# A change to a kernel

A Trainium2 kernel in raw Bass. Each change is traced through the code before it is run; then its result is given, and at the end why.

## The inputs

From the reference program:

~~~python
D_MODEL = 2048
BATCH = 1
SEQ = 256
DEPTH = 1
HEAD_DIM = 128
N_SB_HEADS = 8
N_NSA_HEADS = 8
N_NSA_KV = 2
NSA_GROUP = N_NSA_HEADS // N_NSA_KV
SB_WIDTH = N_SB_HEADS * HEAD_DIM
NSA_WIDTH = N_NSA_HEADS * HEAD_DIM
KV_WIDTH = N_NSA_KV * HEAD_DIM
MIX_WIDTH = SB_WIDTH + NSA_WIDTH
N_GATES = 3 * N_NSA_HEADS
IN_SPLITS = (SB_WIDTH, SB_WIDTH, SB_WIDTH, NSA_WIDTH, KV_WIDTH, KV_WIDTH, KV_WIDTH, KV_WIDTH, KV_WIDTH, KV_WIDTH, N_GATES)
IN_COLS = sum(IN_SPLITS)
Q_BLOCK = 128
CMP_BLOCK = 32
CMP_STRIDE = 16
CMP_HIDDEN = 256
SEL_BLOCK = 64
N_SELECT = 16
SEL_Q_CHUNK = 32
WINDOW = 512
N_BUCKETS = 32
MAX_DISTANCE = 128
PEER_HEADS = 8
PEER_N_KEYS = 128
PEER_N_EXPERTS = PEER_N_KEYS * PEER_N_KEYS
PEER_D_KEY = 256
PEER_TOPK = 16
PEER_TOKEN_CHUNK = 128
EPS = 1e-6
NEG = -1e30
BIG = 1e30
kernel_name = 'hybrid_sb_nsa_peer_layer'
_drawn_inputs = setup_inputs
def setup_inputs(seed: int = 0) -> dict:
    key = jax.random.key(seed)
    ks = jax.random.split(key, 19)
    f32 = jnp.float32
    L = DEPTH
    def nrm(k, shape, scale):
        return jax.random.normal(k, shape, f32) * scale
    def gain(k, shape):
        return 1.0 + 0.02 * jax.random.normal(k, shape, f32)
    return {
        'x': nrm(ks[0], (BATCH, SEQ, D_MODEL), 1.0),
        'norm1_g': gain(ks[1], (L, D_MODEL)),
        'w_in': nrm(ks[2], (L, D_MODEL, IN_COLS), D_MODEL ** -0.5),
        'cmp_pe': nrm(ks[3], (L, CMP_BLOCK, HEAD_DIM), 0.2),
        'cmp_k_w1': nrm(ks[4], (L, CMP_BLOCK * HEAD_DIM, CMP_HIDDEN), (CMP_BLOCK * HEAD_DIM) ** -0.5),
        'cmp_k_w2': nrm(ks[5], (L, CMP_HIDDEN, HEAD_DIM), CMP_HIDDEN ** -0.5),
        'cmp_v_w1': nrm(ks[6], (L, CMP_BLOCK * HEAD_DIM, CMP_HIDDEN), (CMP_BLOCK * HEAD_DIM) ** -0.5),
        'cmp_v_w2': nrm(ks[7], (L, CMP_HIDDEN, HEAD_DIM), CMP_HIDDEN ** -0.5),
        'q_norm_g': gain(ks[8], (L, HEAD_DIM)),
        'k_norm_g': gain(ks[9], (L, HEAD_DIM)),
        'rel_bias_table': nrm(ks[10], (N_BUCKETS, N_NSA_HEADS), 0.5),
        'sb_out_g': gain(ks[11], (L, SB_WIDTH)),
        'nsa_out_g': gain(ks[12], (L, NSA_WIDTH)),
        'w_out': nrm(ks[13], (L, MIX_WIDTH, D_MODEL), MIX_WIDTH ** -0.5),
        'norm2_g': gain(ks[14], (L, D_MODEL)),
        'peer_w_query': nrm(ks[15], (L, D_MODEL, PEER_HEADS * PEER_D_KEY), D_MODEL ** -0.5),
        'peer_sub_keys': nrm(ks[16], (L, PEER_HEADS, 2, PEER_N_KEYS, PEER_D_KEY // 2), (PEER_D_KEY // 2) ** -0.5),
        'peer_expert_u': nrm(ks[17], (L, PEER_N_EXPERTS, D_MODEL), D_MODEL ** -0.5),
        'peer_expert_v': nrm(ks[18], (L, PEER_N_EXPERTS, D_MODEL), 0.5),
    }
def setup_inputs(seed=0):
    import zlib
    import numpy as np
    out = dict(_drawn_inputs(seed))
    spreads = {}
    factors = {'q_norm_g': 3.388,
     'k_norm_g': 3.317,
     'sb_out_g': 28.928,
     'nsa_out_g': 29.453,
     'norm2_g': 16.037}
    for name, (base, spread) in spreads.items():
        noise = np.random.default_rng([zlib.crc32(name.encode()), seed]).standard_normal(out[name].shape)
        drawn = base * np.exp(spread * noise) if base else spread * noise
        out[name] = jnp.asarray(drawn.astype(out[name].dtype))
    for name, factor in factors.items():
        out[name] = (out[name] * factor).astype(out[name].dtype)
    return out
~~~

## The kernel

This version passes the check below. Parts that the changes do not touch are left out, as marked.

~~~python
from contextlib import ExitStack
import numpy as np
import concourse.bass as bass
from concourse import mybir
ALU = mybir.AluOpType
ACT = mybir.ActivationFunctionType
F32 = mybir.dt.float32
F32R = mybir.dt.float32r
U32 = mybir.dt.uint32
AX_X = mybir.AxisListType.X
P = 128
T = 256
D = 2048
TT = T // P
KC = D // P
HD = 128
NH = 8
NG = 2
GROUP = NH // NG
IN_COLS = 5656
EPS = 1e-6
NEG = -1e30
SCALE = HD ** -0.5
CMP_BLOCK, CMP_STRIDE, CMP_HIDDEN = 32, 16, 256
NC = (T - CMP_BLOCK) // CMP_STRIDE + 1
# ... lines 26 to 30 left out
COL_QSB, COL_KSB, COL_VSB, COL_Q = 0, 1024, 2048, 3072
COL_KCMP, COL_VCMP, COL_KSLC, COL_VSLC, COL_KWIN, COL_VWIN, COL_GATE = 4096, 4352, 4608, 4864, 5120, 5376, 5632
N_GATES = IN_COLS - COL_GATE
G_NORM1, G_NORM2, G_MIX, G_Q, G_K, G_PE = 0, 16, 32, 48, 49, 50
G_ALL = G_PE + CMP_BLOCK
RAW = 4
SPLIT = 2
STEP = 1024
CHUNK = 512
W_IN_CHUNKS = COL_GATE // CHUNK
STEPS_PER_CHUNK = D * CHUNK // P // STEP
TAIL_STEPS = 2
TAIL_K = KC // TAIL_STEPS
W_CHUNKS = D // CHUNK
CMP_STEPS = 2 * CMP_BLOCK * HD * CMP_HIDDEN // P // STEP
# ... lines 46 to 52 left out
RAW_CMP = RAW_IN + W_IN_CHUNKS * STEPS_PER_CHUNK
RAW_OUT = RAW_CMP + CMP_STEPS
RAW_QUERY = RAW_OUT + W_CHUNKS * STEPS_PER_CHUNK
RAW_U = RAW_QUERY + W_CHUNKS * STEPS_PER_CHUNK
RAW_V = RAW_U + E_STEPS
SP_IN = 0
SP_TAIL = SP_IN + W_IN_CHUNKS * STEPS_PER_CHUNK
SP_OUT = SP_TAIL + TAIL_STEPS
SP_QUERY = SP_OUT + W_CHUNKS * STEPS_PER_CHUNK
SP_U = SP_QUERY + W_CHUNKS * STEPS_PER_CHUNK
SP_V = SP_U + U_UNITS
CH_IN, CH_TAIL, CH_OUT = 0, W_IN_CHUNKS, W_IN_CHUNKS + 1
CH_QUERY = CH_OUT + W_CHUNKS
BIAS_W = 512
BESIDE = 3
BESIDE_STEPS = BESIDE * STEPS_PER_CHUNK
FIRST_BESIDE = W_IN_CHUNKS - BESIDE
ROUNDS = 2 * NH // 2
NE_T = NE // P
# ... lines 72 to 85 left out
def layer(nc, x, norm1_g, w_in, cmp_pe, cmp_k_w1, cmp_k_w2, cmp_v_w1, cmp_v_w2, q_norm_g, k_norm_g,
          rel_bias_table, sb_out_g, nsa_out_g, w_out, norm2_g, peer_w_query, peer_sub_keys,
          peer_expert_u, peer_expert_v, onehot, out):
    with ExitStack() as ctx:
# ... lines 90 to 92 left out
        def sem(name):
            if name not in sems:
                sems[name] = ctx.enter_context(nc.semaphore(name))
            return sems[name]
        x1_dram = nc.dram_tensor("x1_dram", [T, D], F32, kind="Internal").ap()
        bias_dram = nc.dram_tensor("bias_dram", [NH, P, BIAS_W + 1], F32, kind="Internal").ap()
        big = sb("big", [P, NE_T * T])
        raw = sb("raw", [P, RAW, STEP])
        split_hi = sb("split_hi", [P, SPLIT, STEP], F32R)
        split_lo = sb("split_lo", [P, SPLIT, STEP], F32R)
        ht = sb("ht", [P, KC, 2 * T], F32R)
        ident = sb("ident", [P, P])
# ... lines 105 to 112 left out
        ps = ctx.enter_context(nc.psum_tensor("ps", [P, 8, 512], F32))
        psf = ps[:, :, :].rearrange("p b n -> p (b n)")
# ... lines 115 to 119 left out
        ssq = tiny(8)
        x1_ssq = tiny(TT * W_CHUNKS)
        rstd = tiny(8)
        gates = tiny(TT * N_GATES)
        nssq = tiny(24)
        nrstd = tiny(24)
# ... lines 126 to 134 left out
        krstd = tiny(2)
# ... lines 136 to 142 left out
        X = part(TT * D).rearrange("p (t d) -> p t d", t=TT)
        A_PROJ = TT * D
        PROJ = part(TT * IN_COLS).rearrange("p (t n) -> p t n", t=TT)
        MIX = part(TT * D).rearrange("p (t d) -> p t d", t=TT)
        A_XN = A_PROJ + TT * IN_COLS + TT * D
        XN = part(TT * D).rearrange("p (t d) -> p t d", t=TT)
# ... lines 149 to 156 left out
        A_QT = at_big[0]
        QT = part(NH * T).rearrange("p (h n) -> p h n", h=NH)
        KT = part(2 * NG * T).rearrange("p (b g n) -> p b g n", b=2, g=NG)
        KVC = part(2 * NG * T).rearrange("p (b g n) -> p b g n", b=2, g=NG)
        W2S = part(512).rearrange("p (w n) -> p w n", w=4)
        neg_tri, neg_ones, before = part(P), part(P), part(P)
        cmp_p = KVC.rearrange("p b g n -> p (b g n)")[:, 0:16 * NC]
        SQ = big[:, A_QT:A_QT + 2048]
        SQK = big[:, A_QT + 2048:A_QT + 3072]
        gain_rows = MIX[:, 0, 1536:1536 + P]
        HG = big[:, A_XN:A_XN + 512].rearrange("p (v n) -> p v n", v=2)
        HGT = big[:, A_XN + 512:A_XN + 768].rearrange("p (w n) -> p w n", w=4)
# ... lines 169 to 174 stand in the diff
        tail_raw = MIX[:, 1, BIAS_W:BIAS_W + KC * N_GATES]
        ROWB = MIX[0:NH, 0, 0:BIAS_W]
        TABLE = MIX[0:N_BUCKETS, 0, 1024:1024 + NH]
        ONEHOT = MIX[0:N_BUCKETS, 1, 0:BIAS_W]
        Q = big[:, A_PROJ:A_PROJ + TT * D].rearrange("p (t d) -> p t d", t=TT)
# ... lines 180 to 183 left out
        S = part(4096).rearrange("p (t w n) -> p t w n", t=TT, w=HP)
# ... lines 185 to 210 left out
        raw_loaded = [sem(f"raw_loaded{i}") for i in range(RAW)]
        hi_done, split_done, split_free = sem("hi_done"), sem("split_done"), sem("split_free")
        acc_free = sem("acc_free")
# ... lines 214 to 219 stand in the diff
        @block.sync
        def _(sp):
            def load(slot, src, shape=None):
# ... lines 223 to 225 left out
                sp.dma_start(dst, src).then_inc(raw_loaded[slot], 16)
# ... lines 227 to 231 left out
            for t in range(TT):
                sp.dma_start(X[:, t, :], x_rows[:, t, :]).then_inc(sem(f"x_loaded{t}"), 16)
            for src, row, n in ((norm1_g[0], G_NORM1, 16), (norm2_g[0], G_NORM2, 16), (sb_out_g[0], G_MIX, 8),
                                (nsa_out_g[0], G_MIX + 8, 8), (q_norm_g[0], G_Q, 1), (k_norm_g[0], G_K, 1)):
                sp.dma_start(gain_rows[row:row + n, :], src.rearrange("(a n) -> a n", n=P)).then_inc(sem("gains_loaded"), 16)
# ... lines 237 to 239 left out
            sp.dma_start(W_TAIL, win_k[:, :, COL_GATE:IN_COLS]).then_inc(sem("tail_loaded"), 16)
# ... lines 241 to 245 left out
            for s in range(CMP_STEPS):
                if s < RAW:
                    sp.wait_ge(split_done, SP_TAIL - RAW + s + 1)
# ... lines 249 to 253 left out
            for s in range(RAW):
                sp.wait_ge(cmp_used, CMP_STEPS - RAW + s + 1)
                load(s, wout_k[:, 2 * s:2 * s + 2, 0:CHUNK], (2, CHUNK))
            for s in range(RAW, STEPS_PER_CHUNK):
                sp.wait_ge(split_done, SP_OUT + s - RAW + 1)
# ... lines 259 to 283 left out
            with sp.Fori(1, NE_T // 2) as pair:
                i = pair * 2
                for s in range(RAW):
                    sp.wait_ge(split_done, i * 2 + s - RAW + SP_V + 1)
# ... lines 288 to 296 left out
        def _(pool):
            made = sem("constants")
            pool.memset(ident[:], 0.0).then_inc(made, 1)
# ... lines 300 to 314 left out
            def power(n, v):
                pool.wait_ge(sem("mean_square"), n)
                pool.tensor_tensor(v, v, minus_half[0:v.shape[0], 0:v.shape[1]], ALU.pow).then_inc(sem("inverse_rms"), 1)
            power(1, rstd[:, 0:TT])
            pool.wait_ge(sem("rows_turned"), 1)
            pool.memset(MIX[:, :, 1024:2048], 0.0).then_inc(sem("nsa_cleared"), 1)
            pool.wait_ge(sem("bias_rows"), 1)
# ... lines 322 to 334 stand in the diff
        def _(act):
            act_step = sem("act_step")
            steps = [0]
            def link(ins):
                steps[0] += 1
                ins.then_inc(act_step, 1)
                act.wait_ge(act_step, steps[0])
            def loaded_at(slot, uses):
                act.wait_ge(raw_loaded[slot], 16 * uses)
            def hi_steps(uses0, n0, a, b):
                for s in range(a, b):
                    loaded_at(s % RAW, uses0 + (s // RAW + 1))
                    act.wait_ge(split_free, n0 + s + 1)
                    act.activation(split_hi[:, s % SPLIT, :], raw[:, s % RAW, :], ACT.Copy).then_inc(hi_done, 1)
# ... lines 349 to 375 stand in the diff
            act.preload_act_table_set("natural_log_exp_and_others")
            for n in range(BESIDE_STEPS):
                g = FIRST_BESIDE * STEPS_PER_CHUNK + n
                if n >= SPLIT:
                    loaded(act, g % RAW, RAW_IN + g)
                    act.wait_ge(split_free, SP_IN + g + 1)
                    act.activation(split_hi[:, g % SPLIT, :], raw[:, g % RAW, :], ACT.Copy).then_inc(hi_done, 1)
                b = n // 12
                if n % 12 == 1:
                    act.wait_ge(sem("sb_turned"), b + 1)
                    act.activation(QKT[:, :, 0:T], ps[:, 4:8, 0:T], ACT.Copy, scale=SCALE).then_inc(sem("sb_q"), 1)
                if n % 12 == 4:
                    act.wait_ge(sem("sb_z"), b + 1)
                    link(act.activation(T1, ps[:, 4:8, 0:384], ACT.Abs))
                    act.activation(T1f, T1f, ACT.Exp, scale=-1.0).then_inc(sem("sb_exp_abs"), 1)
# ... lines 391 to 393 left out
                if n % 12 == 9:
                    act.wait_ge(sem("sb_cumsum"), b + 1)
                    act.activation(T1, ps[:, 4:8, 0:384], ACT.Exp).then_inc(sem("sb_exp"), 1)
            act.wait_ge(sem("tail_loaded"), 16)
# ... lines 398 to 411 stand in the diff
            act.activation(HGT.rearrange("p w n -> p (w n)"), ps[:, 4, 0:256], ACT.Copy).then_inc(sem("hidden_t"), 1)
            def round_exp(r):
# ... lines 414 to 420 left out
            def round_turned(r):
# ... lines 422 to 424 left out
                act.activation(T2r[:, r % 2].rearrange("p b n -> p (b n)"), psf[:, 4 * 512:4 * 512 + 6 * P], ACT.Copy).then_inc(sem("ns_pt"), 1)
            for r in range(ROUNDS + 1):
                if r < ROUNDS:
                    round_exp(r)
                if r == 1:
                    act.wait_ge(sem("cmp_shifted"), 1)
# ... lines 431 to 450 stand in the diff
                for n in range(STEPS_PER_CHUNK):
                    hi_steps(c * 2 + RAW_QUERY // RAW, c * STEPS_PER_CHUNK + SP_QUERY, n, n + 1)
                    if n == 1 and c == 1:
                        act.wait_ge(sem("keys_turned"), 1)
                        act.activation(SKT.rearrange("p w n -> p (w n)"), psf[:, 4 * 512:8 * 512], ACT.Copy).then_inc(sem("keys_ready"), 1)
# ... lines 456 to 458 left out
            def unit_part(i, j, u):
                n = i * UNITS + j * UNITS + u
                act.wait_ge(u_turned, n + 1)
                act.wait_ge(split_free, n + SP_U - 1)
                act.activation(unit_hi[:, u * UNIT:(u + 1) * UNIT], ps[:, u, :], ACT.Copy).then_inc(hi_done, 1)
# ... lines 464 to 486 left out
            act.activation(PICK[:, 2], PICK[:, 2], ACT.Exp).then_inc(sem("best_exp"), 1)
# ... lines 488 to 515 left out
            def v_tile(i, j):
                act.wait_ge(split_free, i * 2 + 2 * j + SP_V)
                if j == 0:
                    act.wait_ge(sem("gates_built"), BUILD_STEPS + 2)
                act.activation(w_hi[:, j, :], WACT[:, bass.ds(i + j, 1), :].rearrange("p a c -> p (a c)"), ACT.Copy).then_inc(sem("w_hi_done"), 1)
                for f in range(2):
                    slot = 2 * j + f
                    act.wait_ge(raw_loaded[slot], i * 8 + 16 * (RAW_V // RAW + 1))
                    act.wait_ge(split_free, i * 2 + 2 * j + f + SP_V + 1)
                    act.activation(split_hi[:, f, :], raw[:, slot, :], ACT.Copy).then_inc(hi_done, 1)
# ... lines 526 to 530 left out
        def _(dve):
            dve_step = sem("dve_step")
            steps = [0]
            def link(ins):
                steps[0] += 1
                ins.then_inc(dve_step, 1)
                dve.wait_ge(dve_step, steps[0])
            def flag(name, n=1):
                dve.sem_inc(sem(name), n)
            def lo(slot, n, width=STEP):
                dve.wait_ge(hi_done, n + 1)
                dve.tensor_tensor(split_lo[:, slot % SPLIT, 0:width], raw[:, slot, 0:width],
                                  split_hi[:, slot % SPLIT, 0:width].bitcast(F32), ALU.subtract).then_inc(split_done, 1)
            norms = [0]
            def inverse_rms(dst, sums, n):
                norms[0] += 1
                dve.tensor_scalar(dst, sums, 1.0 / n, EPS, ALU.mult, ALU.add).then_inc(sem("mean_square"), 1)
                dve.wait_ge(sem("inverse_rms"), norms[0])
            def squares(src, dst, dump=None):
# ... lines 550 to 565 stand in the diff
            def bank_pair(parity, width):
                return ps[:, 2 * parity:2 * parity + 2, 0:width]
            def to_proj(c, parity, n_end):
                dve.wait_ge(split_free, n_end + 2)
                dve.tensor_copy(PROJ[:, :, bass.ds(c * CHUNK, CHUNK)], bank_pair(parity, CHUNK)).then_inc(acc_free, 1)
            dve.wait_ge(sem("x_loaded0"), 16)
# ... lines 572 to 578 stand in the diff
            dve.memset(ROWB[:, T + 1:BIAS_W], NEG).then_inc(sem("bias_rows"), 1)
            turned_lo(0, G_NORM1)
            for s in range(SPLIT):
                lo(s, SP_IN + s)
# ... lines 583 to 587 left out
            q_rows = PROJ[:, :, COL_Q:COL_Q + NH * HD]
            gate = gates.rearrange("p (t h r) -> p t h r", t=TT, r=3)
            def q_squares(t):
                return dve.tensor_tensor(SQ[:, t * 1024:(t + 1) * 1024], q_rows[:, t, :], q_rows[:, t, :], ALU.mult)
            def k_squares():
                for b, col in enumerate((COL_KSLC, COL_KWIN)):
# ... lines 594 to 608 stand in the diff
                        o = 16 + b * 4 + t * NG
                        ins = dve.tensor_tensor(v, v, nrstd[:, o:o + NG].unsqueeze(2).broadcast_to([P, NG, HD]), ALU.mult)
                ins.then_inc(sem("nsa_normed"), 1)
            def blocks():
                pe = gain_cols[:, G_PE:G_ALL].unsqueeze(2).broadcast_to([P, CMP_BLOCK, NC])
                dve.wait_ge(sem("blocks_cleared"), 2)
                for v in range(2):
                    for g in range(NG):
                        src = KVC[:, v, g, :]
                        windows = bass.AP(tensor=src.tensor, offset=src.offset, ap=[list(src.ap[0]), [1, CMP_BLOCK], [CMP_STRIDE, NC]])
                        dve.tensor_tensor(BLK[:, v, :, 32 * g:32 * g + NC], windows, pe, ALU.add).then_inc(sem("blocks_ready"), 1)
# ... lines 620 to 626 left out
            def sb_softplus(b):
                dve.wait_ge(sem("sb_ln"), b + 1)
                link(dve.scalar_tensor_tensor(out=T2, in0=ps[:, 4:8, 0:384], scalar=0.0, in1=T1, op0=ALU.max, op1=ALU.add))
                for v in diagonal(T2):
                    dve.tensor_tensor(v, v, mask4, ALU.mult).then_inc(sem("sb_softplus"), 1)
            def sb_weights(b):
                dve.wait_ge(sem("sb_exp"), b + 1)
                for v in diagonal(T1):
                    dve.scalar_tensor_tensor(out=v, in0=v, scalar=1.0, in1=mask4, op0=ALU.min, op1=ALU.mult).then_inc(sem("sb_a"), 1)
            def sb_out(b):
                dve.wait_ge(sem("sb_pv"), b + 1)
                dve.tensor_copy(MIX[:, :, b * 512:(b + 1) * 512].rearrange("p t (h d) -> p h t d", h=4),
                                ps[:, 4:6, :].rearrange("p b (h t d) -> p (b h) t d", h=2, t=TT)).then_inc(sem("sb_out"), 1)
# ... lines 640 to 646 left out
            for n in range(BESIDE_STEPS):
# ... lines 648 to 656 left out
                    sb_softplus(b)
                if n % 12 == 9:
                    sb_weights(b)
# ... lines 660 to 667 stand in the diff
                dve.wait_ge(hi_done, SP_TAIL + s + 1)
                w = TAIL_K * N_GATES
                dve.tensor_tensor(split_lo[:, s, 0:w], tail_raw[:, s * w:(s + 1) * w],
                                  split_hi[:, s, 0:w].bitcast(F32), ALU.subtract).then_inc(split_done, 1)
            dve.wait_ge(sem("kvc_ready"), 1)
            blocks()
# ... lines 674 to 689 stand in the diff
                    dve.wait_ge(sem("ns_p_turned"), r - 1)
                for h in range(2):
                    for t in range(TT):
# ... lines 693 to 698 left out
                dve.tensor_scalar(round_neg[:, r % 2], round_max[:, r % 2], -1.0, None, ALU.mult).then_inc(sem("ns_shifted"), 1)
# ... lines 700 to 721 left out
            dve.tensor_tensor(KCV[0:NC, 0], KCV[0:NC, 0], krstd[0:NC].unsqueeze(2).broadcast_to([NC, NG, HD]), ALU.mult).then_inc(sem("kc_ready"), 1)
            round_scores(1)
            dve.wait_ge(sem("kc_turned"), 1)
            dve.tensor_scalar(KCT.rearrange("p g n -> p (g n)"), ps[:, 4, 256:288], gain_cols[:, G_K:G_K + 1], SCALE, ALU.mult, ALU.mult).then_inc(sem("kct_ready"), 1)
# ... lines 726 to 736 left out
            dve.tensor_tensor(cpr, cpr, row_max.unsqueeze(2).broadcast_to([P, 16, NC]), ALU.subtract).then_inc(sem("cmp_shifted"), 1)
            for r in range(2, ROUNDS + 2):
# ... lines 739 to 741 left out
                if r == 3:
                    dve.wait_ge(sem("cmp_exp"), 1)
                    link(dve.tensor_reduce(row_sum, cpr, AX_X, ALU.add))
                    link(dve.reciprocal(row_sum, row_sum))
                    rs = row_sum.rearrange("p (h t) -> p h t", t=TT)
# ... lines 747 to 755 stand in the diff
                ins = dve.scalar_tensor_tensor(out=v, in0=psf[:, 2048 + n * P:2048 + (n + 1) * P],
# ... lines 757 to 769 stand in the diff
                dve.tensor_tensor(v, v, bank_pair((CH_OUT + c) % 2, CHUNK), ALU.add).then_inc(sem("x1_ready"), 1)
                dve.wait_ge(sem("x1_ready"), c + 1)
                dve.sem_inc(acc_free, 1)
                for t in range(TT):
                    ins = squares(v[:, t, :], x1_ssq[:, t * W_CHUNKS + c:t * W_CHUNKS + c + 1],
                                  XN[:, 0, t * CHUNK:(t + 1) * CHUNK])
# ... lines 776 to 782 stand in the diff
            for s in range(SPLIT):
                lo(s, SP_QUERY + s)
# ... lines 785 to 791 stand in the diff
                dve.tensor_copy(Q[:, :, c * CHUNK:(c + 1) * CHUNK], bank_pair((CH_QUERY + c) % 2, CHUNK)).then_inc(acc_free, 1)
            def scores_out(c):
                dve.wait_ge(sem("scores"), c + 1)
# ... lines 795 to 805 left out
            dve.wait_ge(sem("scores_read"), W_CHUNKS)
            def unit_part(i, j, u):
                dve.wait_ge(hi_done, i * UNITS + j * UNITS + u + SP_U + 1)
                dve.tensor_tensor(unit_lo[:, u * UNIT:(u + 1) * UNIT], ps[:, u, :],
                                  unit_hi[:, u * UNIT:(u + 1) * UNIT].bitcast(F32), ALU.subtract).then_inc(split_done, 1)
            def s_sum_of(i, j):
                dve.wait_ge(split_free, i * UNITS + (j + 1) * UNITS + SP_U + 2)
# ... lines 813 to 815 left out
                dve.tensor_tensor(s_sum[:, j % 2, :], s_sum[:, j % 2, :], ps[:, 4 + j % 2, T:2 * T], ALU.add).then_inc(sem("s_summed"), 1)
# ... lines 817 to 961 left out
            with dve.Fori(0, NE_T // 2) as pair:
                i = pair * 2
                for j in range(2):
# ... lines 965 to 967 left out
                    for f in range(2):
                        dve.wait_ge(hi_done, i * 2 + 2 * j + f + SP_V + 1)
                        dve.tensor_tensor(split_lo[:, f, :], raw[:, 2 * j + f, :],
                                          split_hi[:, f, :].bitcast(F32), ALU.subtract).then_inc(split_done, 1)
            dve.wait_ge(sem("x1_loaded"), 16)
            dve.wait_ge(split_free, SP_V + E_STEPS + 2)
            for t in range(TT):
# ... lines 975 to 985 stand in the diff
                pe.wait_ge(split_done, n + 1)
                for j, k in enumerate(ks):
                    w_h = split_hi[:, slot, j * width:(j + 1) * width]
                    w_l = split_lo[:, slot, j * width:(j + 1) * width]
                    for t in range(TT):
                        h_h = ht[:, k, t * P:(t + 1) * P]
                        h_l = ht[:, k, T + t * P:T + (t + 1) * P]
                        pe.matmul(acc[t], h_h, w_h, start=k == 0, stop=False)
                        pe.matmul(acc[t], h_h, w_l, start=False, stop=False)
                        ins = pe.matmul(acc[t], h_l, w_h, start=False, stop=k == KC - 1)
                ins.then_inc(split_free, 1)
            def rows_turned_lo(use, s):
                pe.wait_ge(sem("ht_lo"), KC * use + max(2 * s + 2, 4))
            def gemm_chunk(ch, parity, n0, use):
                pe.wait_ge(acc_free, ch + 1)
                acc = [ps[:, 2 * parity + t, :] for t in range(TT)]
                for s in range(STEPS_PER_CHUNK):
                    if parity == (CH_IN, CH_OUT, CH_QUERY)[use] % 2:
                        rows_turned_lo(use, s)
                    gemm_step(acc, s % SPLIT, (2 * s, 2 * s + 1), CHUNK, n0 + s, s == STEPS_PER_CHUNK - 1)
# ... lines 1006 to 1028 left out
            def sb_values(b):
                pe.wait_ge(sem("sb_a"), 2 * b + 2)
                for h in range(4):
                    c = COL_VSB + (4 * b + h) * HD
                    o = ps[:, 4 + h // 2, (h % 2) * T:(h % 2 + 1) * T]
                    pe.matmul(o[:, 0:P], T1[:, h, 0:P], PROJ[:, 0, c:c + HD], start=True, stop=True)
# ... lines 1035 to 1043 stand in the diff
                        l = CMP_L * s + j
                        ins = pe.matmul(ps[0:64, v, 0:CMP_HIDDEN], BLK[:, v, l, :], raw[:, g % RAW, j * CMP_HIDDEN:(j + 1) * CMP_HIDDEN],
                                        start=l == 0, stop=l == CMP_BLOCK - 1)
                    ins.then_inc(cmp_used, 1)
# ... lines 1048 to 1051 left out
            pe.sem_inc(split_free, 2)
            pe.wait_ge(sem("constants"), 11)
            pe.wait_ge(sem("gains_loaded"), 16 * 7)
            pe.transpose(psf[:, 0:G_ALL], gain_rows[0:G_ALL, :], ident[0:G_ALL, 0:G_ALL]).then_inc(sem("gains_turned"), 1)
            pe.wait_ge(sem("table_loaded"), 32)
# ... lines 1057 to 1063 stand in the diff
                gemm_chunk(c + 1, 1, c * STEPS_PER_CHUNK + STEPS_PER_CHUNK + SP_IN, 0)
            for n in range(BESIDE_STEPS):
                g = FIRST_BESIDE * STEPS_PER_CHUNK + n
                c, s = g // STEPS_PER_CHUNK, g % STEPS_PER_CHUNK
                if s == 0:
                    pe.wait_ge(acc_free, c + 1)
                b = n // 12
                if n % 12 == 0:
                    if b:
                        pe.wait_ge(sem("sb_out"), b)
# ... lines 1074 to 1082 left out
                if n == BESIDE_STEPS - 2:
                    for v, col in enumerate((COL_KCMP, COL_VCMP)):
                        for g2 in range(NG):
                            ins = turn_head(6 + v, g2 * T, col + g2 * HD)
# ... lines 1087 to 1107 stand in the diff
                for h in range(2):
                    hh = 2 * (r % 4) + h
# ... lines 1110 to 1120 left out
            def round_values(r):
# ... lines 1122 to 1124 left out
                for h in range(2):
                    c = (COL_VSLC, COL_VWIN)[r // 4] + (2 * (r % 4) + h) // GROUP * HD
                    o = ps[:, 6 + r % 2, h * T:(h + 1) * T]
                    pe.matmul(o[:, 0:P], T2r[:, r % 2, 3 * h, :], PROJ[:, 0, c:c + HD], start=True, stop=True)
                    pe.matmul(o[:, P:T], T2r[:, r % 2, 3 * h + 1, :], PROJ[:, 0, c:c + HD], start=True, stop=False)
# ... lines 1130 to 1136 stand in the diff
            ins.then_inc(sem("hidden_turned"), 1)
            pe.wait_ge(sem("k_ready"), 1)
            round_scores(0)
# ... lines 1140 to 1166 left out
            for b in range(16):
                ins = pe.transpose(psf[0:NC, b * P:(b + 1) * P], cmp_p[:, b * NC:(b + 1) * NC], ident[:, :])
            ins.then_inc(sem("cmp_p_turned"), 1)
            pe.wait_ge(sem("cmp_pt"), 1)
            pe.wait_ge(sem("ns_out"), ROUNDS)
# ... lines 1172 to 1183 stand in the diff
                    for t in range(TT):
                        ins = pe.transpose(psf[:, 4 * 512 + w * T + t * P:4 * 512 + w * T + (t + 1) * P],
                                           Q[:, t, (4 * c + w) * P:(4 * c + w + 1) * P], ident[:, :])
# ... lines 1187 to 1197 left out
            for c in range(1, W_CHUNKS):
                pe.wait_ge(acc_free, CH_QUERY + c + 1)
                for n in range(STEPS_PER_CHUNK):
                    if n == 0 and c == 1:
                        pe.wait_ge(sem("keys_loaded"), 16)
                        pe.wait_ge(sem("ht_lo"), 3 * KC)
# ... lines 1204 to 1227 left out
            def u_tile(i, j, last=False):
                for u in range(UNITS):
# ... lines 1230 to 1234 left out
                    acc = ps[:, 4 + j % 2, :]
# ... lines 1236 to 1270 left out
            def v_tile(i, j, first, last):
                pe.wait_ge(sem("w_lo_done"), i + j + 1)
                for f in range(2):
                    pe.wait_ge(split_done, i * 2 + 2 * j + f + SP_V + 1)
                    for t in range(TT):
                        g_h = w_hi[:, j, t * P:(t + 1) * P]
                        g_l = w_lo[:, j, t * P:(t + 1) * P]
                        for c in range(2):
                            acc = ps[:, 4 * t + 2 * f + c, :]
# ... lines 1280 to 1314 left out
~~~

## The check

Each version is built for the chip and then run in the instruction-level simulator with its race detector on. The run must end, and the outputs must be finite and agree with the reference within bounds. A version can fail by a data race, a semaphore race, a deadlock, NaN or inf, wrong values, a read of memory that it has not written, or a refusal by the build. The simulator fills memory that was never written with NaN and refuses most reads of bytes that still belong to an earlier tile.

## Change 1, to the kernel above

~~~diff
--- before.py
+++ after.py
@@ -169,6 +169,7 @@
         KCV = big[:, A_XN + 768:A_XN + 1280].rearrange("p (v g n) -> p v g n", v=2, g=NG)
         KCT = big[:, A_XN + 1280:A_XN + 1312].rearrange("p (g n) -> p g n", g=NG)
         KSQ = big[:, A_XN + 1312:A_XN + 1568].rearrange("p (g n) -> p g n", g=NG)
+        GATES_T = big[0:N_GATES, A_XN + 1312:A_XN + 1568]
         BLK = PROJ[:, :, 0:CMP_BLOCK * 64].rearrange("p v (l n) -> p v l n", l=CMP_BLOCK)
         PCT = PROJ[:, 0, 0:2048].rearrange("p (b n) -> p b n", b=16)
         W_TAIL = MIX[:, 1, BIAS_W:BIAS_W + KC * N_GATES].rearrange("p (k n) -> p k n", k=KC)
@@ -214,6 +215,8 @@
         u_turned = sem("u_turned")
         cmp_used = sem("cmp_used")
         x1_stored, out_stored = sem("x1_stored"), sem("out_stored")
+        def turned_at(use, k):
+            return (2 * KC // 4 + k % 4) * T if use == 1 and k < KC // 2 else k * T
         def loaded(eng, slot, g):
             eng.wait_ge(raw_loaded[slot], 16 * (g // RAW + 1))
         block = ctx.enter_context(nc.Block())
@@ -322,13 +325,15 @@
             pool.dma_start(bias_dram[:, :, 0:BIAS_W], ROWB.unsqueeze(1).broadcast_to([NH, P, BIAS_W])).then_inc(sem("bias_stored"), 16)
             pool.wait_ge(sem("bias_stored"), 16)
             pool.dma_start(BIAS, bass.AP(tensor=bias_dram.tensor, offset=P, ap=[[BIAS_W, P], [P * (BIAS_W + 1), NH], [1, 384]])).then_inc(sem("bias_loaded"), 16)
+            power(2, nrstd[:, 0:TT * NH])
             pool.wait_ge(sem("sb_turned"), 2)
             for v in range(2):
                 pool.memset(PROJ[:, v, 0:CMP_BLOCK * 64], 0.0).then_inc(sem("blocks_cleared"), 1)
-            power(2, nrstd)
-            power(3, krstd[0:NC])
-            power(4, rstd[:, 0:2 * TT])
-            power(5, rstd[:, 0:TT])
+            power(3, nrstd[:, TT * NH:24])
+            power(4, rstd[:, 0:TT])
+            power(5, krstd[0:NC])
+            power(6, rstd[:, TT:2 * TT])
+            power(7, rstd[:, 0:TT])
             pool.wait_ge(sem("picks_turned"), 1)
             pool.memset(WACT[:, ROUTE_TILES:NE_T, :], 1.0).then_inc(sem("gates_cleared"), 1)
         @block.scalar
@@ -349,27 +354,25 @@
             def hi_product(raw0, n0, chunks):
                 with act.Fori(0, chunks) as c:
                     hi_steps(c * 2 + raw0 // RAW, c * STEPS_PER_CHUNK + n0, SPLIT, STEPS_PER_CHUNK + SPLIT)
-            def turned_hi(use, gain0):
-                for k in range(KC):
+            def turned_hi(use, gain0, k0=0, k1=KC):
+                for k in range(k0, k1):
                     if k % 2 == 0:
                         act.wait_ge(sem("rows_turned"), (KC // 2) * use + k // 2 + 1)
-                    act.activation(ht[:, k, 0:T], psf[:, k * T:(k + 1) * T], ACT.Copy,
+                    o = turned_at(use, k)
+                    act.activation(ht[:, k, 0:T], psf[:, o:o + T], ACT.Copy,
                                    scale=gain_cols[:, gain0 + k:gain0 + k + 1]).then_inc(sem("ht_hi"), 1)
             def squares(src, dst):
                 act.activation(XN[:, 1, 0:src.shape[1]], src, ACT.Square, accum_out=dst).then_inc(sem("act_squares"), 1)
-            def scale_rows(use, n, src, parts):
-                w = D // parts
+            def scale_rows(n, src, a=0, b=D, r=1):
                 act.wait_ge(sem("inverse_rms"), n)
-                for h in range(parts):
-                    act.activation(XN[:, 1, h * w:(h + 1) * w], src[:, 1, h * w:(h + 1) * w], ACT.Copy,
-                                   scale=rstd[:, parts + h:parts + h + 1]).then_inc(sem("rows_normed"), 1)
+                act.activation(XN[:, 1, a:b], src[:, 1, a:b], ACT.Copy, scale=rstd[:, r:r + 1]).then_inc(sem("rows_normed"), 1)
             act.wait_ge(sem("x_loaded1"), 16)
             squares(X[:, 1, :], ssq[:, 1:2])
             act.wait_ge(sem("gains_turned"), 1)
             link(act.activation(gain_cols[:], psf[:, 0:G_ALL], ACT.Copy))
             act.sem_inc(sem("gains_ready"), 1)
             act.wait_ge(sem("act_squares"), 1)
-            scale_rows(0, 1, X, 1)
+            scale_rows(1, X)
             turned_hi(0, G_NORM1)
             hi_steps(RAW_IN // RAW, SP_IN, 0, SPLIT)
             hi_product(RAW_IN, SP_IN, FIRST_BESIDE)
@@ -398,14 +401,17 @@
             for s in range(TAIL_STEPS):
                 act.wait_ge(split_free, SP_TAIL + s + 1)
                 act.activation(split_hi[:, s, 0:TAIL_K * N_GATES], tail_raw[:, s * TAIL_K * N_GATES:(s + 1) * TAIL_K * N_GATES], ACT.Copy).then_inc(hi_done, 1)
-            act.wait_ge(acc_free, 2 + CH_TAIL + 1)
-            act.activation(gates.rearrange("p (t n) -> p t n", t=TT), PROJ[:, :, COL_GATE:IN_COLS], ACT.Exp, scale=-1.0).then_inc(sem("gate_exp"), 1)
+            act.wait_ge(split_free, SP_OUT + 2)
+            act.activation(GATES_T, ps[0:N_GATES, 2, 0:T], ACT.Exp, scale=-1.0).then_inc(sem("gate_exp"), 1)
             def q_out(b):
                 act.wait_ge(sem("q_turned"), b + 1)
                 act.activation(QT.rearrange("p h n -> p (h n)")[:, b * 1024:(b + 1) * 1024], psf[:, 6 * 512:8 * 512], ACT.Copy,
                                scale=gain_cols[:, G_Q:G_Q + 1]).then_inc(sem("q_ready"), 1)
             q_out(0)
+            scale_rows(4, MIX, 0, D // 2, 1)
+            turned_hi(1, G_MIX, 0, 4)
             q_out(1)
+            turned_hi(1, G_MIX, 4, 8)
             act.wait_ge(cmp_used, CMP_STEPS)
             act.activation(HG[0:64], ps[0:64, 0:2, 0:CMP_HIDDEN], ACT.Gelu_apprx_tanh).then_inc(sem("hidden"), 1)
             act.wait_ge(sem("hidden_turned"), 1)
@@ -431,20 +437,26 @@
                     act.activation(cmp_p, cmp_p, ACT.Exp).then_inc(sem("cmp_exp"), 1)
                 if r:
                     round_turned(r - 1)
+                if r == 4:
+                    hi_steps(RAW_OUT // RAW, SP_OUT, 0, SPLIT)
             act.wait_ge(sem("cmp_p_turned"), 1)
             act.activation(PCT[0:NC].rearrange("p b n -> p (b n)"), psf[0:NC, 0:2048], ACT.Copy).then_inc(sem("cmp_pt"), 1)
             def queries_turned(c):
                 act.wait_ge(sem("pq_turned"), c + 1)
                 act.activation(PQT.rearrange("p w n -> p (w n)")[:, c * 1024:(c + 1) * 1024],
                                psf[:, 4 * 512:6 * 512], ACT.Copy).then_inc(sem("pq_ready"), 1)
+            hi_steps(RAW_OUT // RAW, SP_OUT, SPLIT, SPLIT + 1)
             act.wait_ge(sem("nsa_out"), 1)
             squares(MIX[:, 1, 1024:2048], ssq[:, 3:4])
+            hi_steps(RAW_OUT // RAW, SP_OUT, SPLIT + 1, SPLIT + 2)
             act.wait_ge(sem("act_squares"), 2)
-            hi_steps(RAW_OUT // RAW, SP_OUT, 0, SPLIT)
-            scale_rows(1, 4, MIX, 2)
-            turned_hi(1, G_MIX)
-            hi_product(RAW_OUT, SP_OUT, W_CHUNKS)
-            scale_rows(2, 5, X, 1)
+            scale_rows(6, MIX, D // 2, D, 3)
+            turned_hi(1, G_MIX, KC // 2, KC)
+            hi_steps(RAW_OUT // RAW, SP_OUT, SPLIT + 2, STEPS_PER_CHUNK)
+            for c in range(1, W_CHUNKS):
+                hi_steps(c * 2 + RAW_OUT // RAW, c * STEPS_PER_CHUNK + SP_OUT, 0, STEPS_PER_CHUNK)
+            hi_steps(RAW_QUERY // RAW, SP_QUERY, 0, SPLIT)
+            scale_rows(7, X)
             turned_hi(2, G_NORM2)
             hi_steps(RAW_QUERY // RAW, SP_QUERY, SPLIT, STEPS_PER_CHUNK)
             for c in range(1, W_CHUNKS):
@@ -550,16 +562,14 @@
                 if dump is None:
                     dump = XN[:, 0, 0:src.shape[1]]
                 return dve.tensor_tensor_reduce(dump, src, src, 1.0, 0.0, ALU.mult, ALU.add, dst)
-            def scale_rows(src, parts):
-                w = D // parts
-                for h in range(parts):
-                    dve.tensor_scalar(XN[:, 0, h * w:(h + 1) * w], src[:, 0, h * w:(h + 1) * w],
-                                      rstd[:, h:h + 1], None, ALU.mult).then_inc(sem("rows_normed"), 1)
-            def turned_lo(use, gain0):
-                for k in range(KC):
+            def scale_rows(src, a=0, b=D, r=0):
+                dve.tensor_scalar(XN[:, 0, a:b], src[:, 0, a:b], rstd[:, r:r + 1], None, ALU.mult).then_inc(sem("rows_normed"), 1)
+            def turned_lo(use, gain0, k0=0, k1=KC):
+                for k in range(k0, k1):
+                    o = turned_at(use, k)
                     if k % 2 == 0:
                         dve.wait_ge(sem("ht_hi"), KC * use + k + 2)
-                    dve.scalar_tensor_tensor(out=ht[:, k, T:2 * T], in0=psf[:, k * T:(k + 1) * T],
+                    dve.scalar_tensor_tensor(out=ht[:, k, T:2 * T], in0=psf[:, o:o + T],
                                              scalar=gain_cols[:, gain0 + k:gain0 + k + 1],
                                              in1=ht[:, k, 0:T].bitcast(F32), op0=ALU.mult,
                                              op1=ALU.subtract).then_inc(sem("ht_lo"), 1)
@@ -572,7 +582,7 @@
             link(squares(X[:, 0, :], ssq[:, 0:1]))
             dve.wait_ge(sem("act_squares"), 1)
             inverse_rms(rstd[:, 0:TT], ssq[:, 0:TT], D)
-            scale_rows(X, 1)
+            scale_rows(X)
             dve.memset(s_sum[:], 0.0).then_inc(acc_free, 2)
             dve.wait_ge(sem("bias_mm"), 1)
             link(dve.tensor_copy(ROWB[:, 0:T + 1], ps[0:NH, 7, 0:T + 1]))
@@ -594,15 +604,15 @@
                     k_rows = PROJ[:, :, col:col + NG * HD]
                     ins = dve.tensor_tensor(SQK[:, b * 512:(b + 1) * 512].rearrange("p (t n) -> p t n", t=TT), k_rows, k_rows, ALU.mult)
                 link(ins)
-            def nsa_scales():
-                link(dve.tensor_reduce(nssq, big[:, A_QT:A_QT + 3072].rearrange("p (h d) -> p h d", d=HD), AX_X, ALU.add))
+            def nsa_scales(a, b):
+                link(dve.tensor_reduce(nssq[:, a:b], big[:, A_QT + a * HD:A_QT + b * HD].rearrange("p (h d) -> p h d", d=HD), AX_X, ALU.add))
                 norms[0] += 1
-                dve.tensor_scalar(nrstd, nssq, 1.0 / HD, EPS, ALU.mult, ALU.add).then_inc(sem("mean_square"), 1)
-            def nsa_norm():
+                dve.tensor_scalar(nrstd[:, a:b], nssq[:, a:b], 1.0 / HD, EPS, ALU.mult, ALU.add).then_inc(sem("mean_square"), 1)
+            def q_norm(t):
+                v = q_rows[:, t, :].rearrange("p (h d) -> p h d", d=HD)
+                dve.tensor_tensor(v, v, nrstd[:, t * NH:(t + 1) * NH].unsqueeze(2).broadcast_to([P, NH, HD]), ALU.mult)
+            def k_norm():
                 dve.wait_ge(sem("inverse_rms"), norms[0])
-                for t in range(TT):
-                    v = q_rows[:, t, :].rearrange("p (h d) -> p h d", d=HD)
-                    dve.tensor_tensor(v, v, nrstd[:, t * NH:(t + 1) * NH].unsqueeze(2).broadcast_to([P, NH, HD]), ALU.mult)
                 for b, col in enumerate((COL_KSLC, COL_KWIN)):
                     for t in range(TT):
                         v = PROJ[:, t, col:col + NG * HD].rearrange("p (g d) -> p g d", d=HD)
@@ -660,8 +670,16 @@
                 if n == 11:
                     dve.wait_ge(sem("bias_loaded"), 16)
                     sb_out(0)
-                if n in (14, 15):
-                    q_squares(n - 14)
+                if n == 2:
+                    q_squares(0)
+                if n == 3:
+                    link(q_squares(1))
+                if n == 4:
+                    nsa_scales(0, TT * NH)
+                if n == 7:
+                    dve.wait_ge(sem("inverse_rms"), norms[0])
+                if n in (7, 8):
+                    q_norm(n - 7)
             dve.wait_ge(sem("cv_turned"), 1)
             dve.tensor_copy(KVC.rearrange("p b g n -> p (b g n)"), psf[:, 6 * 512:8 * 512]).then_inc(sem("kvc_ready"), 1)
             for s in range(TAIL_STEPS):
@@ -674,16 +692,26 @@
             to_proj(W_IN_CHUNKS - 1, (W_IN_CHUNKS - 1) % 2, SP_TAIL)
             dve.wait_ge(acc_free, 2 + W_IN_CHUNKS)
             k_squares()
-            nsa_scales()
-            dve.wait_ge(split_free, SP_OUT + 2)
-            dve.tensor_copy(PROJ[:, :, COL_GATE:IN_COLS], bank_pair(CH_TAIL % 2, N_GATES)).then_inc(acc_free, 1)
-            nsa_norm()
+            nsa_scales(TT * NH, 24)
             sb_out(1)
             dve.wait_ge(sem("gate_exp"), 1)
-            link(dve.tensor_scalar(gates, gates, 1.0, None, ALU.add))
-            link(dve.reciprocal(gates, gates))
+            link(dve.tensor_scalar(GATES_T, GATES_T, 1.0, None, ALU.add))
+            dve.reciprocal(GATES_T, GATES_T).then_inc(sem("gates_ready"), 1)
+            k_norm()
+            dve.wait_ge(sem("sb_out"), 2)
+            for t in range(TT):
+                ins = squares(MIX[:, t, 0:1024], ssq[:, t:t + 1], XN[:, t, 0:1024])
+            link(ins)
+            norms[0] += 1
+            dve.tensor_scalar(rstd[:, 0:TT], ssq[:, 0:TT], 2.0 / D, EPS, ALU.mult, ALU.add).then_inc(sem("mean_square"), 1)
+            dve.wait_ge(sem("gates_turned"), 1)
+            dve.tensor_copy(gates, ps[:, 2, T:T + TT * N_GATES]).then_inc(acc_free, 1)
+            dve.wait_ge(acc_free, 2 + CH_TAIL + 1)
             dve.wait_ge(sem("k_turned"), 1)
             dve.tensor_scalar(KT.rearrange("p b g n -> p (b g n)"), psf[:, 2 * 512:4 * 512], gain_cols[:, G_K:G_K + 1], SCALE, ALU.mult, ALU.mult).then_inc(sem("k_ready"), 1)
+            dve.wait_ge(sem("inverse_rms"), norms[0])
+            scale_rows(MIX, 0, D // 2, 0)
+            turned_lo(1, G_MIX, 0, 8)
             def round_scores(r):
                 dve.wait_ge(sem("ns_s"), r + 1)
                 if r >= 2:
@@ -747,9 +775,9 @@
                     cf = coef.rearrange("p (h t) -> p h t", t=TT)
                     link(dve.tensor_tensor(cf, rs, gate[:, :, :, 0].rearrange("p t h -> p h t"), ALU.mult))
                     link(dve.tensor_scalar(cf[:, :, 0], cf[:, :, 0], has_block, None, ALU.mult))
-                    for t in range(TT):
-                        ins = squares(MIX[:, t, 0:1024], ssq[:, 2 * t:2 * t + 1], PROJ[:, 1, t * 1024:(t + 1) * 1024])
-                    link(ins)
+                if r == 7:
+                    for n in range(SPLIT):
+                        lo(n, SP_OUT + n)
             dve.wait_ge(sem("cmp_pv"), 1)
             for n in range(16):
                 v = MIX[:, n % TT, 1024 + n // TT * HD:1024 + (n // TT + 1) * HD]
@@ -757,13 +785,15 @@
                                                scalar=coef[:, n:n + 1], in1=v, op0=ALU.mult, op1=ALU.add)
             link(ins)
             flag("nsa_out")
-            link(squares(MIX[:, 0, 1024:2048], ssq[:, 1:2]))
+            link(squares(MIX[:, 0, 1024:2048], ssq[:, 2:3]))
             dve.wait_ge(sem("act_squares"), 2)
-            for s in range(SPLIT):
-                lo(s, SP_OUT + s)
-            inverse_rms(rstd[:, 0:2 * TT], ssq[:, 0:2 * TT], D // 2)
-            scale_rows(MIX, 2)
-            turned_lo(1, G_MIX)
+            norms[0] += 1
+            dve.tensor_scalar(rstd[:, TT:2 * TT], ssq[:, TT:2 * TT], 2.0 / D, EPS, ALU.mult, ALU.add).then_inc(sem("mean_square"), 1)
+            lo(SPLIT, SP_OUT + SPLIT)
+            dve.wait_ge(sem("inverse_rms"), norms[0])
+            scale_rows(MIX, D // 2, D, 2)
+            lo(SPLIT + 1, SP_OUT + SPLIT + 1)
+            turned_lo(1, G_MIX, KC // 2, KC)
             def to_x1(c):
                 dve.wait_ge(split_free, SP_OUT + (c + 1) * STEPS_PER_CHUNK + 2)
                 v = X[:, :, c * CHUNK:(c + 1) * CHUNK]
@@ -776,7 +806,7 @@
                 if c == W_CHUNKS - 1:
                     link(ins)
             for c in range(W_CHUNKS):
-                for s in range(0 if c else SPLIT, STEPS_PER_CHUNK):
+                for s in range(0 if c else SPLIT + 2, STEPS_PER_CHUNK):
                     lo(s % RAW, SP_OUT + c * STEPS_PER_CHUNK + s)
                     if s == 1 and c:
                         to_x1(c - 1)
@@ -785,7 +815,7 @@
             to_x1(W_CHUNKS - 1)
             link(dve.tensor_reduce(ssq[:, 0:TT], x1_ssq.rearrange("p (t c) -> p t c", t=TT), AX_X, ALU.add))
             inverse_rms(rstd[:, 0:TT], ssq[:, 0:TT], D)
-            scale_rows(X, 1)
+            scale_rows(X)
             turned_lo(2, G_NORM2)
             def to_q(c):
                 dve.wait_ge(split_free, SP_QUERY + (c + 1) * STEPS_PER_CHUNK + 2)
@@ -975,11 +1005,12 @@
                 dve.tensor_tensor(X1[:, t, :], X1[:, t, :], psf[:, t * D:(t + 1) * D], ALU.add).then_inc(sem("out_ready"), 1)
         @block.tensor
         def _(pe):
-            def turn_rows(use):
-                pe.wait_ge(sem("rows_normed"), (2, 6, 8)[use])
-                for k in range(KC):
+            def turn_rows(use, normed, k0=0, k1=KC):
+                pe.wait_ge(sem("rows_normed"), normed)
+                for k in range(k0, k1):
                     for t in range(TT):
-                        ins = pe.transpose(psf[:, k * T + t * P:k * T + (t + 1) * P], XN[:, t, k * P:(k + 1) * P], ident[:, :])
+                        o = turned_at(use, k) + t * P
+                        ins = pe.transpose(psf[:, o:o + P], XN[:, t, k * P:(k + 1) * P], ident[:, :])
                     if k % 2:
                         ins.then_inc(sem("rows_turned"), 1)
             def gemm_step(acc, slot, ks, width, n, last):
@@ -1035,9 +1066,9 @@
                     pe.matmul(o[:, P:T], T1[:, h, P:T], PROJ[:, 0, c:c + HD], start=True, stop=False)
                     ins = pe.matmul(o[:, P:T], T1[:, h, T:T + P], PROJ[:, 1, c:c + HD], start=False, stop=True)
                 ins.then_inc(sem("sb_pv"), 1)
-            def compress(v):
+            def compress(v, a, b):
                 pe.wait_ge(sem("blocks_ready"), 2 * v + 2)
-                for s in range(CMP_STEPS // 2):
+                for s in range(a, b):
                     g = v * CMP_STEPS // 2 + s
                     loaded(pe, g % RAW, RAW_CMP + g)
                     for j in range(CMP_L):
@@ -1057,7 +1088,7 @@
             pe.matmul(ps[0:NH, 7, :], TABLE, ONEHOT, start=True, stop=True).then_inc(sem("bias_mm"), 1)
             pe.wait_ge(sem("gains_ready"), 1)
             pe.wait_ge(sem("bias_rows"), 1)
-            turn_rows(0)
+            turn_rows(0, 2)
             with pe.Fori(0, FIRST_BESIDE // 2) as pair:
                 c = pair * 2
                 gemm_chunk(c, 0, c * STEPS_PER_CHUNK + SP_IN, 0)
@@ -1087,21 +1118,39 @@
                     ins.then_inc(sem("cv_turned"), 1)
             pe.wait_ge(acc_free, CH_TAIL + 1)
             for s in range(TAIL_STEPS):
-                gemm_step([ps[:, 2 + t, 0:N_GATES] for t in range(TT)], s % SPLIT,
-                          range(TAIL_K * s, TAIL_K * (s + 1)), N_GATES, SP_TAIL + s, s == TAIL_STEPS - 1)
+                pe.wait_ge(split_done, SP_TAIL + s + 1)
+                for j in range(TAIL_K):
+                    k = TAIL_K * s + j
+                    w_h = split_hi[:, s, j * N_GATES:(j + 1) * N_GATES]
+                    w_l = split_lo[:, s, j * N_GATES:(j + 1) * N_GATES]
+                    acc = ps[0:N_GATES, 2, 0:T]
+                    pe.matmul(acc, w_h, ht[:, k, 0:T], start=k == 0, stop=False)
+                    pe.matmul(acc, w_h, ht[:, k, T:2 * T], start=False, stop=False)
+                    ins = pe.matmul(acc, w_l, ht[:, k, 0:T], start=False, stop=k == KC - 1)
+                ins.then_inc(split_free, 1)
             pe.wait_ge(acc_free, 2 + W_IN_CHUNKS)
-            compress(0)
+            compress(0, 0, 4)
+            pe.wait_ge(sem("gates_ready"), 1)
+            for t in range(TT):
+                ins = pe.transpose(ps[:, 2, T + t * N_GATES:T + (t + 1) * N_GATES], GATES_T[:, t * P:(t + 1) * P], ident[0:N_GATES, 0:N_GATES])
+            ins.then_inc(sem("gates_turned"), 1)
+            pe.wait_ge(sem("kvc_ready"), 1)
             pe.wait_ge(sem("nsa_normed"), 1)
-            pe.wait_ge(sem("kvc_ready"), 1)
             turn_queries(0)
             pe.wait_ge(acc_free, 2 + CH_TAIL + 1)
             for b, col in enumerate((COL_KSLC, COL_KWIN)):
                 for g in range(NG):
                     ins = turn_head(2 + b, g * T, col + g * HD)
             ins.then_inc(sem("k_turned"), 1)
+            compress(0, 4, 8)
+            pe.wait_ge(sem("sb_out"), 2)
+            turn_rows(1, 4, 0, 4)
             pe.wait_ge(sem("q_ready"), 1)
             turn_queries(1)
-            compress(1)
+            compress(1, 0, 4)
+            pe.wait_ge(sem("ht_lo"), KC + 4)
+            turn_rows(1, 4, 4, 8)
+            compress(1, 4, 8)
             def round_scores(r):
                 if r >= 2:
                     pe.wait_ge(sem("ns_shifted"), r - 1)
@@ -1130,7 +1179,7 @@
                     ins = pe.matmul(o[:, P:T], T2r[:, r % 2, 3 * h + 2, :], PROJ[:, 1, c:c + HD], start=False, stop=True)
                 ins.then_inc(sem("ns_pv"), 1)
             pe.wait_ge(sem("hidden"), 1)
-            pe.wait_ge(sem("sb_out"), 2)
+            pe.wait_ge(sem("ht_lo"), KC + 8)
             for v in range(2):
                 for f in range(2):
                     ins = pe.transpose(ps[:, 4, (2 * v + f) * 64:(2 * v + f + 1) * 64], HG[0:64, v, f * P:(f + 1) * P], ident[0:64, 0:64])
@@ -1172,12 +1221,16 @@
             for b in range(16):
                 ins = pe.matmul(psf[:, 2048 + b * P:2048 + (b + 1) * P], PCT[0:NC, b, :], KCV[0:NC, 1, b // TT // GROUP, :], start=True, stop=True)
             ins.then_inc(sem("cmp_pv"), 1)
-            turn_rows(1)
-            with pe.Fori(0, W_CHUNKS // 2) as pair:
-                c = pair * 2
-                gemm_chunk(c + CH_OUT, CH_OUT % 2, c * STEPS_PER_CHUNK + SP_OUT, 1)
-                gemm_chunk(c + CH_OUT + 1, 1 - CH_OUT % 2, c * STEPS_PER_CHUNK + STEPS_PER_CHUNK + SP_OUT, 1)
-            turn_rows(2)
+            acc = [ps[:, 2 * (CH_OUT % 2) + t, :] for t in range(TT)]
+            for n in range(STEPS_PER_CHUNK):
+                if n == 3:
+                    pe.wait_ge(sem("nsa_out"), 1)
+                    turn_rows(1, 6, KC // 2, KC)
+                pe.wait_ge(sem("ht_lo"), KC + 2 * n + 2)
+                gemm_step(acc, n % SPLIT, (2 * n, 2 * n + 1), CHUNK, SP_OUT + n, n == STEPS_PER_CHUNK - 1)
+            for c in range(1, W_CHUNKS):
+                gemm_chunk(CH_OUT + c, (CH_OUT + c) % 2, c * STEPS_PER_CHUNK + SP_OUT, 1)
+            turn_rows(2, 8)
             def turn_chunk(c):
                 pe.wait_ge(acc_free, 2 + CH_QUERY + c + 1)
                 for w in range(4):
~~~

### Trace

1. The hunks, in order.
 - GATES_T: new alias on partitions 0..23, columns A_XN+1312..1568, the same bytes as KSQ.
 - turned_at(use,k): for use 1 and k<8, offset (8+k%4)*256, which is psf 2048..3071, banks 4 and 5. Otherwise k*256.
 - Pool: `power` goes from five calls to seven, with call 2 moved before the sb_turned wait.
 - Act: turned_hi takes ranges, scale_rows is single, gate Exp reads `ps[0:24,2,0:256]`, the SB half is turned around q_out, and w_out hi steps are spread out.
 - DVE: the matching split of norms, gates, squares and lo steps.
 - PE: the tail GEMM is transposed into bank 2, gates are transposed to bank 2 columns 256..303, compress is split 4+4, the SB half of MIX is turned early, and w_out chunk 0 starts before nsa_out.

2. Power order. Pool runs 1 rstd, 2 nrstd[0:16], 3 nrstd[16:24], 4 rstd[0:2], 5 krstd, 6 rstd[2:4], 7 rstd[0:2]. DVE raises mean_square in this order: inverse_rms (1), nsa_scales(0,16) at n=4 (2), nsa_scales(16,24) (3), SB squares (4), krstd in left-out lines (5), NSA half (6), x1 (7). `norms[0]` agrees at each: k_norm waits 3, the SB scale waits 4, Act waits 4, 6, 7. The krstd inverse_rms is presumably a norms increment to 5. Can call 2 delay Pool? It precedes the sb_turned>=2 wait. DVE at n=4 needs only earlier beside work. bias_loaded is issued before it. No cycle is visible.

3. q_squares at n=2,3 and q_norm at 7,8. Q columns 3072..4095 are chunks 6 and 7; FIRST_BESIDE is 9-3=6 (4608/512=9... COL_GATE=5632, 5632/512=11, so W_IN_CHUNKS=11 and FIRST_BESIDE=8). Chunks 6,7 end before the beside phase, so at n=2 is chunk 7 copied to PROJ? The beside loop's to_proj is in left-out lines 648-656. Chunk 7's split_free arrives before beside chunk 8 progresses. 4. With real numbers, W_IN_CHUNKS = 5632/512 = 11, STEPS_PER_CHUNK = 8 and FIRST_BESIDE = 8, correcting step 3. Q columns 3072..4095 are chunks 6 and 7, written by DVE's `to_proj`. Are they complete when `if n == 2: q_squares(0)` reads them?
 - The order must come from a wait or an explicit drain, since the Trainium skill says the DRAIN after every DVE op does not make a same-engine read-after-write safe.
 - At n=2, `lo` of step 66 waits for hi_done. Act's hi of 66 waits `split_free >= 67`, and with the two initial credits that means step 64 is done.
 - Step 64 needs `acc_free >= 9`, which is two initial credits plus seven copies, so chunks 0..6. It also needs split_done of step 64.
 - `to_proj(7)` waits for step 63 (`n_end + 2`), so it is issued at about lo(65). Nothing in this chain covers its completion.
 - The old place, n=14, was covered: hi of that step needs step 76, in chunk 9, whose `acc_free >= 10` includes chunk 7's copy.
 - K keeps its explicit guard, `dve.wait_ge(acc_free, 2 + W_IN_CHUNKS)`, before k_squares. Q has no counterpart of 10 at n=2.
 - Lines 583-587 and 648-656 are left out, so a covering wait there cannot be excluded. The printed lines contain none, and this stays open.

5. nsa_scales and q_norm. q_squares(1) is linked, nssq is linked, nrstd[0:16] waits for inverse_rms 2 at n=7. Slices 0..2047 and 2048..3071 of A_QT match 16 and 24 heads. Closed.

6. Gates. CH_TAIL=11, so PE waits acc_free 12 (chunk 9 out of banks 2 and 3). Operands are w_h [128,24] and ht [128,256], output [24,256] in bank 2. Act's Exp waits `split_free >= SP_OUT + 2`, both tail steps. DVE adds 1 and inverts, with a link between, then raises gates_ready. PE transposes [24,128] twice into columns 256..303, and DVE copies 48 columns in (t n) order, which gate expects. Acc_free is then 2+11+1 = 14, and PE waits for 14 before writing K into banks 2 and 3. Compress(0) stays in bank 0. Closed.

7. Does removing DVE's split_free wait before `sb_out(1)` expose W_TAIL, at MIX[:,1,512:896]? DVE's tail lo waits for both tail hi_done counts, so Act has finished reading. DVE's own reads precede the awaited acc_free copy. Closed.

8. XN aliases. SB squares and scaled rows use XN[:,t,0:1024], overlapping HG, HGT and KCV[768:1024]. HG is written after cmp_used 16; compress(1,4,8) follows the last SB transpose on PE, and matmuls complete in order. GATES_T at 1312..1567 lies outside 0:1024, and KSQ comes later. The NSA dump over KCV follows cmp_pv. Closed.

9. Banks 4 and 5 for SB rows. k=0..3 fill offsets 2048..3071; k=4..7 reuse them after `ht_lo >= 20`. DVE k=0 waits for ht_hi 18, so Act is already past bank 4 and on bank 5. PE waits sb_out 2 before the first write and ht_lo 24 before HG goes to bank 4. Closed.

10. Deadlock trips. rows_normed is 2, then 4, 6, 8. PE's compress(0,0,4), gate transposes, q turn, K turn and first SB turn each wait for something Act or DVE issues earlier. For w_out, hi/lo 0 and 1 come at rounds 4 and 7. PE step 0 frees hi 2 and step 1 frees hi 3, both before the wait on act_squares 2 can matter. DVE lo(2) precedes PE step 2. Step 3 is held for nsa_out and rows_normed 6, then waits ht_lo 24; step 7 waits 32. Banks 0 and 1 hold the accumulators while k=8..15 go to banks 4..7. DVE resumes at step 4. No cycle appears.

11. Values. SB sums sit in ssq 0,1 and NSA sums in 2,3, each scaled by 2/D, and the rstd columns match those used. w_out chunks 1..3 issue eight hi steps each, and query hi 0,1 precede scale_rows(7). Closed.

12. Weighing. Only step 4 is left: `q_squares(0)` moved from n=14 to n=2 and lost the implied order behind chunk 7's copy into PROJ. The accumulators, aliases and counts elsewhere close. The forecast is an unordered read of PROJ on DVE, a data race, with doubt because the left-out lines could hold a wait.

Verdict before the run: it fails with a data race (chance of passing: 45 in 100).

### Result

The version failed with a data race.

~~~text
RaceCondition: Single-core race (core 0)
READ(big) without proper synchronization with prior op WRITE(big) which is DVE instruction #97, but this READ is only synchronized with DVE instructions through #95.
Prior Instruction I-1696 : DVE TensorCopy wait:S[split_free]>=66 out=[dt.float32@big_set+7680:[[32768, 128], [5656, 2], [1, 512]]] in=[dt.float32@ps_set+1024:[[4096, 128], [1, 1024]]]  update:S[acc_free]++1
Current Instruction I-1701 : DVE TensorTensor out=[dt.float32@big_set+27696:[[32768, 128], [1, 1024]]] in=[dt.float32@big_set+7168:[[32768, 128], [1, 1024]], dt.float32@big_set+7168:[[32768, 128], [1, 1024]]] op=AluOpType.mult 
~~~

## Trying a fix

Step 4 of the trace found this fault. The prior WRITE, `DVE TensorCopy` I-1696 with `S[split_free]>=66`, is chunk 7's `to_proj`; the current READ, I-1701, is `q_squares(0)`, synchronized only through #95, not #97. A wait for that copy's `acc_free` must precede it.

~~~diff
--- before.py
+++ after.py
@@ -672,4 +672,5 @@
                     sb_out(0)
                 if n == 2:
+                    dve.wait_ge(acc_free, 2 + FIRST_BESIDE)
                     q_squares(0)
                 if n == 3:
~~~

`2 + FIRST_BESIDE` is 10: two credits from the `s_sum` memset and the copies of chunks 0 to 7, all on DVE. The message lists chunk 7's copy as prior to the read, so the wait should be reachable and cover both Q chunks, for `q_squares(1)` and `q_norm` too. The risk is a second fault that the first one hid, in the early gates, the moved MIX halves or a left-out alias. Chance of passing: 71 in 100.

The patched version passed the check.

The run confirms that a wait for `acc_free` of 10 before `q_squares(0)` ends the reported race and that no second fault shows in the simulator; the patched version was not run on a chip. The patch cures the fault and keeps the early `q_squares`. It gives up only the freedom of the DVE to start that read before chunk 7's copy has completed. The printed code shows no other place to mend.

## Why change 1 failed

The rule is from the Trainium skill's VectorE page: the DRAIN after every DVE op does not make a same-engine read-after-write safe. Before the change, the read at n=14 stood behind an `acc_free` count that included chunk 7's copy, likely carried to the DVE by `lo` in left-out lines. That page also says one intervening DVE op removed the stale read; whether one stands here rests on left-out lines, so harm on a chip is unclear.

The trace in hindsight. Step 4 decided it, and its counts hold: 67, 9 and chunks 0 to 6 at n=2; 10 at n=14. It rested on left-out lines for the place of `to_proj(7)` and of `lo`. The result settles its doubt: no wait that covers the copy stands there.

Step 3 is false in "FIRST_BESIDE is 9-3=6": it is 11-3=8, as the parenthesis of the same step already gives and step 4 repeats. Step 5 is loose in "match 16 and 24 heads": columns 2048 to 3071 hold 1024/128 = 8 heads, and 24 is only the end index.

Step 2 guessed at the krstd increment in left-out lines. The patched version supports the closed steps in the simulator only.

To carry over. When a read is moved earlier, recompute which semaphore values its new place implies, and check that they still include the completion of the instruction that wrote those bytes, also when both run on the same engine.
